# A change to a kernel

A Trainium2 kernel in raw Bass. Each change is traced through the code before it is run; then its result is given, and at the end why.

## The inputs

From the reference program:

~~~python
D_MODEL = 1024
BATCH = 1
SEQ = 512
DEPTH = 2
BLOCK_Q = 128
EPS = 1e-6
SB_HEADS = 8
SB_HEAD_DIM = 64
MLA_HEADS = 8
MLA_Q_LORA = 256
MLA_KV_LORA = 128
MLA_NOPE = 64
MLA_ROPE = 32
MLA_V = 64
ROPE_THETA = 10000.0
DSA_HEADS = 8
DSA_HEAD_DIM = 64
IDX_HEADS = 8
IDX_DIM = 32
TOPK_MAX = 256
REL_BUCKETS = 32
REL_MAX_DIST = 128
N_BRANCH = 3
BRANCH_WIDTH = 512
IN_SIZES = (SB_HEADS * SB_HEAD_DIM, SB_HEADS * SB_HEAD_DIM, SB_HEADS * SB_HEAD_DIM,
            MLA_Q_LORA, MLA_KV_LORA, MLA_ROPE,
            DSA_HEADS * DSA_HEAD_DIM, DSA_HEAD_DIM, DSA_HEAD_DIM,
            IDX_HEADS * IDX_DIM, IDX_DIM, IDX_HEADS,
            BRANCH_WIDTH, BRANCH_WIDTH, BRANCH_WIDTH,
            N_BRANCH * D_MODEL)
D_IN = sum(IN_SIZES)
kernel_name = 'hybrid_sb_mla_dsa_gated_block'
_gather_rows = jax.vmap(lambda a, i: a[i])
_drawn_inputs = setup_inputs
def setup_inputs(seed: int = 0) -> dict:
    key = jax.random.key(seed)
    ks = jax.random.split(key, 17)
    f32 = jnp.float32
    def nrm(k, shape, scale):
        return jax.random.normal(k, shape, f32) * scale
    def gain(k, shape):
        return 1.0 + 0.02 * jax.random.normal(k, shape, f32)
    x = jax.random.normal(ks[0], (BATCH, SEQ, D_MODEL), f32)
    offset = jax.random.randint(ks[1], (BATCH, 1), 0, 1024, dtype=jnp.int32)
    positions = offset + jnp.arange(SEQ, dtype=jnp.int32)[None, :]
    return {
        'x': x,
        'positions': positions,
        'norm_g': gain(ks[2], (DEPTH, D_MODEL)),
        'w_in': nrm(ks[3], (DEPTH, D_MODEL, D_IN), D_MODEL ** -0.5),
        'mla_q_norm_g': gain(ks[4], (DEPTH, MLA_Q_LORA)),
        'mla_kv_norm_g': gain(ks[5], (DEPTH, MLA_KV_LORA)),
        'mla_w_uq': nrm(ks[6], (DEPTH, MLA_Q_LORA, MLA_HEADS * (MLA_NOPE + MLA_ROPE)), MLA_Q_LORA ** -0.5),
        'mla_w_ukv': nrm(ks[7], (DEPTH, MLA_KV_LORA, MLA_HEADS * (MLA_NOPE + MLA_V)), MLA_KV_LORA ** -0.5),
        'mla_q_g': gain(ks[8], (DEPTH, MLA_NOPE + MLA_ROPE)),
        'mla_k_g': gain(ks[9], (DEPTH, MLA_NOPE + MLA_ROPE)),
        'dsa_q_g': gain(ks[10], (DEPTH, DSA_HEAD_DIM)),
        'dsa_k_g': gain(ks[11], (DEPTH, DSA_HEAD_DIM)),
        'rel_bias': nrm(ks[12], (REL_BUCKETS, DSA_HEADS), 0.5),
        'gate_b': nrm(ks[13], (DEPTH, N_BRANCH, D_MODEL), 0.02),
        'w_branch': nrm(ks[14], (DEPTH, N_BRANCH, BRANCH_WIDTH, D_MODEL), BRANCH_WIDTH ** -0.5),
        'w_out': nrm(ks[15], (DEPTH, D_MODEL, D_MODEL), D_MODEL ** -0.5),
    }
def setup_inputs(seed=0):
    import zlib
    import numpy as np
    out = dict(_drawn_inputs(seed))
    spreads = {}
    factors = {'norm_g': 3.956,
     'mla_q_norm_g': 8.0,
     'mla_kv_norm_g': 8.0,
     'mla_q_g': 8.0,
     'mla_k_g': 8.0,
     'dsa_q_g': 8.0,
     'dsa_k_g': 8.0,
     'gate_b': 8.0}
    for name, (base, spread) in spreads.items():
        noise = np.random.default_rng([zlib.crc32(name.encode()), seed]).standard_normal(out[name].shape)
        drawn = base * np.exp(spread * noise) if base else spread * noise
        out[name] = __import__('jax').numpy.asarray(drawn.astype(out[name].dtype))
    for name, factor in factors.items():
        out[name] = (out[name] * factor).astype(out[name].dtype)
    return out
~~~

## The kernel

This version passes the check below. Parts that the changes do not touch are left out, as marked.

~~~python
from contextlib import ExitStack
import math
import numpy as np
import concourse.bass as bass
from concourse import mybir
ALU = mybir.AluOpType
ACT = mybir.ActivationFunctionType
F32 = mybir.dt.float32
F32R = mybir.dt.float32r
BF16 = mybir.dt.bfloat16
I32 = mybir.dt.int32
AX_X = mybir.AxisListType.X
P = 128
D = 1024
S = 512
DEPTH = 2
KT = D // P
ST = S // P
HEADS = 8
# ... lines 20 to 27 left out
EPS = 1e-6
# ... lines 29 to 37 left out
SLAB = 264
# ... lines 39 to 42 left out
OFF = [P * (t * (t + 1) // 2) for t in range(ST)]
SOFF = [P * (t * ST - t * (t - 1) // 2) for t in range(ST)]
STRIPS = P * ST * (ST + 1) // 2
# ... lines 46 to 52 left out
def constants():
    r = np.arange(P)
    eye = np.eye(P)
# ... lines 56 to 73 left out
def slab_plan():
    plan = ["small", "ix_q", "sa_q0", "sa_q1", "sa_k0", "sa_k1", "sa_v0", "sa_v1",
            "ckv_dsk", "ds_q0", "ds_q1", "c_q", "uq", "ukv"]
# ... lines 77 to 82 left out
SLABS = slab_plan()
NS = len(SLABS)
SLAB_NO = {n: i for i, n in enumerate(SLABS)}
RAW, RING = 2, 2
N_SOFT = 2 * HEADS * ST
S_RING, T_RING = 2, 2
T_LAG, AV_LAG = 3, 5
# ... lines 90 to 95 stand in the diff
        self.sem, self.name, self.known = sem, name, known
        self.n, self.events = 0, {}
    def tick(self, *event, by=1):
        self.n += by
        self.events[event] = self.n
        return self.sem, by
    def at(self, *event):
        return self.sem, self.known[self.name][event] if self.name in self.known else 1
def build(nc, x, positions, norm_g, w_in, q_norm_g, kv_norm_g, w_uq, w_ukv, mla_q_g, mla_k_g,
          dsa_q_g, dsa_k_g, rel_bias, gate_b, w_branch, w_out, consts, out, bias_dram, known):
    signals = {}
    ctx = ExitStack()
    with ctx:
        def signal(name):
            signals[name] = Signal(ctx.enter_context(nc.semaphore(name)), name, known)
            return signals[name]
        arena_bytes = 207 * 1024
        arena_base = (nc.sbuf_base + 63) // 64 * 64
        ctx.enter_context(nc.sbuf_tensor("arena", [P, arena_bytes // 4], F32))
        base = arena_base
        cursor = [base]
        def place(name, shape, dt, at=None):
            size = int(np.prod(shape[1:])) * (2 if dt == BF16 else 4)
            size = (size + 31) // 32 * 32
            if at is None:
                at = cursor[0]
                cursor[0] += size
                assert cursor[0] <= base + arena_bytes, (name, cursor[0] - base)
            return nc.alloc_sbuf_tensor_at(name, shape, dt, offset=at), at + size
# ... lines 125 to 127 left out
        eye, suffix, all_later, ones, per_head, first_qk, big_eye_f, causal_f = (
# ... lines 129 to 135 left out
        gain = sb("gain", [P, N_GAINS + 3 * KT])
        gains = sb("gains", [P, DEPTH, N_GAINS + 3 * KT])
        stat = sb("stat", [P, 64])
        x_sb = sb("x_sb", [P, ST, D])
        h_hi = sb("h_hi", [P, KT, S], F32R)
        h_lo = sb("h_lo", [P, KT, S], F32R)
        raw = sb("raw", [P, RAW, KT * SLAB])
        w_hi = sb("w_hi", [P, RING, KT * SLAB], F32R)
# ... lines 144 to 151 stand in the diff
        ds_v = sb("ds_v", [P, ST, HD])
        ix_w = sb("ix_w", [P, ST, HEADS])
        score = sb("score", [P, STRIPS])
# ... lines 155 to 158 left out
        sa_v_at = cursor[0]
        sa_v = sb("sa_v", [P, ST, BW])
        q_head, at = place("q_head", [P, 2, S], F32, sa_q_at)
        k_head, at = place("k_head", [P, 2, S], F32, at)
        q_sq, at = place("q_sq", [P, S], F32, at)
        q_rs, at = place("q_rs", [P, S], F32, at)
        k_rs, at = place("k_rs", [P, S], F32, at)
        v_b = place("v_b", [P, ST, BW], F32, sa_v_at)[0]
        y_dsa = place("y_dsa", [P, 4, S], F32, sa_v_at)[0]
# ... lines 168 to 172 left out
        bias = place("bias", [P, 2, STRIPS], F32, lora_at)[0]
# ... lines 174 to 178 left out
        soft, at = place("soft", [P, 3, S], F32, tmp_at)
        sp, at = place("sp", [P, 2, STRIPS], F32, at)
        gain_row = place("gain_row", [P, D], F32, at)[0]
        stick_a, end = place("stick_a", [P, 2, S], F32, at)
        probs, at = place("probs", [P, PR, S], F32, tmp_at)
        probs_t, at = place("probs_t", [P, PTR, S], F32, at)
        ix_q, at = place("ix_q_sb", [P, 2, S], F32, tmp_at)
        ix_k, at = place("ix_k_sb", [P, S], F32, at)
        ix_relu, at = place("ix_relu", [P, 3, S], F32, at)
        cursor[0] = end
        assert cursor[0] <= base + arena_bytes, cursor[0] - base
        br_hi, at = place("br_hi", [P, 4, S], F32R, u_at)
        br_lo, at = place("br_lo", [P, 4, S], F32R, at)
        merged, at = place("merged", [P, KT, S], F32, at)
        assert at <= sa_v_at, (at, sa_v_at)
        gate, at = place("gate", [P, 4, S], F32, sa_v_at + 4 * S * 4)
# ... lines 195 to 200 stand in the diff
        edge = place("edge", [P, P], F32, u_at + 4096)[0]
        step = place("step", [P, 4, P // 4], F32, u_at + 8192)[0]
        step_f = place("step_w", [P, 32], F32, u_at + 10240)[0]
        prev_f = place("prev_w", [P, 32], F32, u_at + 11264)[0]
        reach = place("reach", [P, 8, S], F32, y_at)[0]
        bias_out = place("bias_out", [P, 2, S], F32, u_at + 12288)[0]
        ang = place("ang", [P, S], F32, u_at + 16384)[0]
        turns = place("turns", [P, S], F32, u_at + 18432)[0]
        bank = [ctx.enter_context(nc.psum_tensor(f"bank{i}", [P, S], F32)) for i in range(8)]
# ... lines 210 to 212 left out
        x_in = signal("x_in")
        setup_dve = signal("setup_dve")
        cos_done = signal("cos_done")
        reach_ready = signal("reach_ready")
        bias_mm = signal("bias_mm")
# ... lines 218 to 224 stand in the diff
        hi_ready = signal("hi_ready")
        x_stat = signal("x_stat")
        dve_stat = signal("dve_stat")
        xn_ready = signal("xn_ready")
        x_turned = signal("x_turned")
        h_hi_done = signal("h_hi_done")
        h_lo_done = signal("h_lo_done")
        dense = signal("dense")
        act_evac = signal("act_evac")
        dve_evac = signal("dve_evac")
# ... lines 235 to 262 left out
        up_gated = signal("up_gated")
        merge = signal("merge")
        merged_hi = signal("merged_hi")
# ... lines 266 to 277 stand in the diff
        dense_tiles = (["ix_k", "k_pe"] + [f"nat{s}" for s in range(ST)] + ["ix_q0", "ix_q1"]
                       + [f"sa_q{j}" for j in range(4)] + [f"sa_k{j}" for j in range(4)]
                       + ["c_kv", "ds_k"] + [f"ds_q{j}" for j in range(4)] + ["c_q0", "c_q1"]
# ... lines 281 to 297 left out
        def hslab(name, kt, a, b, hi=True, width=2 * P):
            t = w_hi if hi else w_lo
            return t[:, SLAB_NO[name] % RING, kt * width + a:kt * width + b]
        def br_split(e, l, n, m):
# ... lines 302 to 305 left out
            e.copy(br_hi[:, m, :], yt).then_inc(*merged_hi.tick("br", n, m))
# ... lines 307 to 310 left out
        def _(sp_eng):
            e = sp_eng
            e.dma_start(mats[:], consts).then_inc(*consts_in.tick("mats", by=16))
            e.dma_start(pos_i[:], positions[0:1, :].to_broadcast([P, S])).then_inc(*pos_in.tick("pos", by=16))
            e.wait_ge(*setup_dve.at("steps_zero"))
            for qq in range(4):
                e.dma_start(step_f[32 * qq:32 * qq + 32, 8 * qq:8 * qq + 8], rel_bias).then_inc(*pos_in.tick("rb", qq, by=16))
                e.dma_start(prev_f[32 * qq + 1:32 * qq + 32, 8 * qq:8 * qq + 8],
                            rel_bias[0:BUCKETS - 1, :]).then_inc(*pos_in.tick("rbp", qq, by=16))
            for s in range(ST):
                e.dma_start(x_sb[:, s, :], x[0, s * P:(s + 1) * P, :]).then_inc(*x_in.tick("x", s, by=16))
            for G in range(S // 16):
                w = P * (G // 8 + 1)
                e.wait_ge(*bias_evac.at(G))
                e.dma_start(bias_dram[:, 16 * G:16 * G + 16, 0:w].rearrange("h q k -> q h k"),
                            bias_out[:, G % 2, 0:w]).then_inc(*bias_stored[G % 2].tick(G, by=16))
            def pieces(name, l):
                slot = raw[:, SLAB_NO[name] % RAW, :]
                wl = w_in[l].rearrange("(c p) n -> p c n", p=P)
                def cols(view, a, col, n):
                    return view[:, :, a:a + n], wl[:, :, col:col + n]
                v8 = slot[:, 0:KT * SLAB].rearrange("p (c n) -> p c n", c=KT)
                v256 = slot[:, 0:KT * 2 * P].rearrange("p (c n) -> p c n", c=KT)
                v512 = slot[:, 0:4 * S].rearrange("p (c n) -> p c n", c=4)
                if name == "small":
                    return ([cols(v8, 32 * i, COL["ix_k"], 32) for i in range(4)]
                            + [cols(v8, 128, COL["ds_v"], HD), cols(v8, 192, COL["k_pe"], 32),
                               cols(v8, 224, COL["k_pe"] + 16, 16), cols(v8, 240, COL["k_pe"], 16),
                               cols(v8, 256, COL["ix_w"], HEADS)])
                if name == "ckv_dsk":
                    return [cols(v256, 0, COL["c_kv"], P), cols(v256, P, COL["ds_k"], HD),
                            cols(v256, P + HD, COL["ds_k"], HD)]
                if name == "uq":
                    v = slot[:, 0:2 * 8 * P].rearrange("p (c h n) -> p c h n", c=2, h=HEADS)
                    src = w_uq[l].rearrange("(c p) (h n) -> p c h n", p=P, h=HEADS)
                    return [r for c in range(2) for r in (
                        (v[:, c, :, 0:QK], src[:, c, :, :]),
                        (v[:, c, :, QK:QK + 16], src[:, c, :, NOPE + 16:QK]),
                        (v[:, c, :, QK + 16:P], src[:, c, :, NOPE:NOPE + 16]))]
                if name == "ukv":
                    return [(slot[:, 0:HEADS * P], w_ukv[l])]
                if name.startswith("sa_v"):
                    j = int(name[-1])
                    return [(v512, wl[:, 4 * j:4 * j + 4, COL["sa_v"]:COL["sa_v"] + BW])]
                if name.startswith("up"):
                    n, half = int(name[2]), int(name[4])
                    return [(v512, w_branch[l, n].rearrange("(c p) n -> p c n", p=P)[:, :, half * S:(half + 1) * S])]
                if name.startswith("out"):
                    c, j = int(name[3]), int(name[5])
                    return [(v512, w_out[l].rearrange("(c p) n -> p c n", p=P)[:, 4 * j:4 * j + 4, c * S:(c + 1) * S])]
                if name[0] in "zg":
                    n, j = int(name[1]), int(name[3])
                    col = COL[name[0]] + n * (BW if name[0] == "z" else D) + 2 * P * j
                elif name in ("ix_q", "c_q"):
                    col = COL[name]
# ... lines 366 to 385 stand in the diff
                for h in range(HEADS):
                    if h >= 2:
                        e.wait_ge(*row_max.at(N_SOFT // 2 + 4 * (h - 2) + ST - 1))
                    else:
                        e.wait_ge(*dense.at(f"kh{HEADS - 1}"))
                    for t in range(ST):
                        e.dma_start(bias[:, h % 2, OFF[t]:OFF[t] + P * (t + 1)],
                                    bias_dram[h, t * P:(t + 1) * P, 0:P * (t + 1)]
# ... lines 394 to 400 stand in the diff
                e.dma_start(out[0, s * P:(s + 1) * P, :], x_sb[:, s, :]).then_inc(stored.sem, 16)
            e.wait_ge(stored.sem, 16 * ST)
        def slab_size(name):
            if name == "small":
                return KT * SLAB
            if name == "ukv":
                return HEADS * P
            return KT * 2 * P
        def last_use(name):
            if name == "small":
# ... lines 411 to 419 left out
            if name == "ukv":
# ... lines 421 to 423 left out
            if name.startswith("out"):
                return out_mm, (int(name[3]), int(name[5]), ST - 1)
# ... lines 426 to 430 left out
        def wait_ring_slot(e, name):
            s = SLAB_NO[name]
            if s >= RING:
                sig, event = last_use(SLABS[s - RING])
                e.wait_ge(*sig.at(*event))
# ... lines 436 to 442 stand in the diff
        def split_lo(e, name, part=None):
            s, n = SLAB_NO[name], slab_size(name)
            a, b = (0, n) if part is None else (part * n // 2, (part + 1) * n // 2)
            e.wait_ge(*hi_ready.at(name, part or 0))
            e.tensor_tensor(w_lo[:, s % RING, a:b], raw[:, s % RAW, a:b],
                            w_hi[:, s % RING, a:b].bitcast(F32), ALU.subtract).then_inc(*lo_signal(name).tick(name))
# ... lines 449 to 456 left out
        def _(pe):
            pe.wait_ge(*consts_in.at("mats"))
            for G in range(S // 16):
# ... lines 460 to 462 left out
                for g4 in range(4):
# ... lines 464 to 467 left out
                    mm.then_inc(*bias_mm.tick(g))
            meet(pe, 1)
            with pe.Fori(0, DEPTH) as l:
                def use(name):
                    pe.wait_ge(*lo_signal(name).at(name))
# ... lines 473 to 486 left out
                    b = tile_bank(tile)
                    return three(b[0:m, :], [(hslab(name, k, a, a + m, True, width), hslab(name, k, a, a + m, False, width),
                                              h_hi[:, k, :], h_lo[:, k, :]) for k in range(KT)])
# ... lines 490 to 505 stand in the diff
                    b = tile_bank(f"nat{s}")
                    q = slice(s * P, (s + 1) * P)
                    mm = three(b[:, 0:136], [(h_hi[:, k, q], h_lo[:, k, q], hslab("small", k, P, SLAB, True, SLAB),
                                              hslab("small", k, P, SLAB, False, SLAB)) for k in range(KT)])
                    mm.then_inc(*dense.tick(f"nat{s}"))
                use("ix_q")
# ... lines 512 to 521 left out
                for part in ("sa_q", "sa_k"):
                    for j in range(4):
                        if j % 2 == 0:
                            use(f"{part}{j // 2}")
                        project(f"{part}{j}", f"{part}{j // 2}", (j % 2) * P, P).then_inc(*dense.tick(f"{part}{j}"))
# ... lines 527 to 586 left out
                        pe.wait_ge(*act_evac.at(tile + "sq"))
# ... lines 588 to 610 left out
                ukv = [w[:, SLAB_NO["ukv"] % RING, 0:HEADS * P].rearrange("p (h n) -> p h n", h=HEADS) for w in (w_hi, w_lo)]
# ... lines 612 to 727 left out
                pe.wait_ge(*merge.at("lo", KT - 1))
                for c in range(2):
                    for j in range(2):
                        use(f"out{c}_{j}")
                        for s in range(ST):
                            if j == 0 and c == 1:
                                pe.wait_ge(*x_new.at(0, s))
                            elif j == 0 and s < 2:
# ... lines 736 to 738 left out
                            three(bank[2 + s][:, :],
                                  [(m_hi[:, 4 * j + k, q], m_lo[:, 4 * j + k, q], hslab(name, k, 0, S, True, S),
                                    hslab(name, k, 0, S, False, S)) for k in range(4)],
                                  start=j == 0, stop=j == 1).then_inc(*out_mm.tick(c, j, s))
# ... lines 743 to 748 stand in the diff
                                ).then_inc(*gains_in.tick(i, rows.start, by=16))
                column(0, slice(0, P), kv_norm_g)
                column(1, slice(0, P), q_norm_g[:, 0:P])
# ... lines 752 to 759 left out
                for ll in range(DEPTH):
                    for n in range(3):
                        e.dma_start(gains[:, ll, N_GAINS + 8 * n:N_GAINS + 8 + 8 * n],
                                    gate_b[ll, n].rearrange("(m p) -> p m", p=P)
                                    ).then_inc(*gains_in.tick("b", ll, n, by=16))
            e.wait_ge(*setup_dve.at("angle"))
            e.activation(ang[64:P, :], turns[64:P, :], ACT.Sin).then_inc(*cos_done.tick("sin"))
            for G in range(S // 16):
                w = P * (G // 8 + 1)
                e.wait_ge(*bias_mm.at(4 * G + 3))
                if G >= 2:
# ... lines 771 to 794 stand in the diff
                units = [(h, t) for h in range(HEADS) for t in range(1, ST)]
                for u, (h, t) in enumerate(units):
                    w = P * (t + 1)
# ... lines 798 to 800 left out
                    e.activation(ix_relu[:, u % 3, 0:w], bank[2 + u % 4][:, 0:w], ACT.Relu, scale=IDX_DIM ** -0.5
                                 ).then_inc(*ix_relu_done.tick(u))
                hi(3)
                nxt = 4
                for part, dst in (("sa_q", sa_q), ("sa_k", sa_k)):
                    for j in range(4):
                        e.wait_ge(*dense.at(f"{part}{j}"))
                        e.copy(dst[:, j, :], dbank(f"{part}{j}")[:, :]).then_inc(*act_evac.tick(f"{part}{j}"))
                        if j % 2:
                            hi(nxt)
                            nxt += 1
                hi(8)
                for s in range(ST):
                    e.wait_ge(*dense.at("sa_v", 1, s))
                    e.copy(sa_v[:, s, :], bank[2 + s][:, :]).then_inc(*act_evac.tick("sa_v", s))
                hi(9)
                def rs_of(tile, n, dst, scale=1.0):
                    e.wait_ge(*norm_sum.at(tile))
                    e.activation(dst, bank[NORM][:, :], ACT.Ln, bias=stat[:, 60:61], scale=1.0 / n
                                 ).then_inc(*act_evac.tick(tile + "ln"))
                    e.wait_ge(*act_evac.at(tile + "ln"))
                    b = 0.0 if scale == 1.0 else stat[:, 61:62] if scale == HD ** -0.5 else stat[:, 62:63]
                    e.activation(dst, dst, ACT.Exp, scale=-0.5, bias=b).then_inc(*act_evac.tick(tile + "rs"))
                units = [(h, kt) for h in range(HEADS) for kt in reversed(range(ST))]
                fill = ["c_kv", "ds_k", "ds_q0", "ds_q1", "ds_q2", "ds_q3", "c_q0", "c_q1"]
                for i in range(len(units) + 5):
                    if i < len(units):
# ... lines 828 to 830 left out
                        e.activation(v, v, ACT.Exp).then_inc(*stick_exp.tick("exp", i))
                        e.wait_ge(*stick_exp.at("exp", i))
                        e.activation(v, v, ACT.Ln, bias=1.0).then_inc(*stick_exp.tick("ln", i))
                    k = i // 4
                    if i % 4 == 1 and k < len(fill):
# ... lines 836 to 839 left out
                        e.activation(norm_sq[:, :], dbank(tile)[:, :], ACT.Square).then_inc(*act_evac.tick(tile + "sq"))
# ... lines 841 to 851 left out
                    if i == 4:
                        e.wait_ge(*dve_evac.at("c_kv"))
                        e.copy(ckv_hi[:, :], norm_out[:, :]).then_inc(*act_evac.tick("ckv_hi"))
                    if i == 33:
                        for c in range(2):
                            e.wait_ge(*dve_evac.at(f"c_q{c}"))
                            e.copy(cq_hi[:, c, :], cq_out[c][:, :]).then_inc(*act_evac.tick(f"cq_hi{c}"))
# ... lines 859 to 866 left out
                for s in range(ST):
# ... lines 868 to 870 left out
                    e.copy(v_b[:, s, :], dbank(f"v_b{s}")[:, :]).then_inc(*act_evac.tick(f"v_b{s}"))
# ... lines 872 to 888 left out
                def exp_of(u):
# ... lines 890 to 894 left out
                    dst = probs[:, u % PR, 0:w]
                    e.activation(dst, s_bank(u)[:, 0:w] if br == "mla" else dst, ACT.Exp, bias=stat[:, 16 + u % 4:17 + u % 4],
                                 accum_out=stat[:, 20 + u % 4:21 + u % 4]).then_inc(*probs_exp.tick(u))
# ... lines 898 to 902 left out
                for i in range(N_SOFT + AV_LAG + 1):
                    u = i - AV_LAG - 1
                    if 0 <= u and u % 8 == 7:
                        e.wait_ge(*pv_done.at("soft", u))
                        pair = u // 8
                        dst = y[:, 4 + pair, :] if pair < 4 else y_dsa[:, pair - 4, :]
                        e.copy(dst, bank[Y][:, :]).then_inc(*y_out["mla" if pair < 4 else "dsa"].tick(pair % 4))
# ... lines 910 to 921 left out
                    if 0 <= u < N_SOFT and soft_units[u][0] == "dsa":
# ... lines 923 to 925 left out
                        e.copy(probs_t[:, u % PTR, 0:w], t_bank(u)[:, 0:w]).then_inc(*probs_t_ready["dsa"].tick(u))
# ... lines 927 to 932 left out
                for n in range(3):
# ... lines 934 to 945 left out
                    for half in range(2):
                        for m in range(4):
# ... lines 948 to 952 left out
                            e.activation(gate[:, m, :], dbank(f"g{n}_{mm}")[:, :], ACT.Sigmoid,
                                         bias=gain[:, N_GAINS + g:N_GAINS + 1 + g]).then_inc(*gate_sig.tick(f"g{n}_{mm}"))
                            if m % 2:
                                hi(nxt)
                                nxt += 1
                        if n == 2:
                            for m in range(4 * half, 4 * half + 4):
                                e.wait_ge(*merge.at("sum", 16 + m))
                                e.copy(m_hi[:, m, :], merged[:, m, :]).then_inc(*merged_hi.tick(m))
# ... lines 962 to 971 stand in the diff
            e.memset(step_f[:, :], 0.0).then_inc(*setup_dve.tick("z0"))
            e.memset(prev_f[:, :], 0.0).then_inc(*setup_dve.tick("steps_zero"))
            e.memset(stat[:, 60:61], EPS).then_inc(*setup_dve.tick("c0"))
            e.memset(stat[:, 61:62], math.log(HD ** -0.5)).then_inc(*setup_dve.tick("c1"))
            e.memset(stat[:, 62:63], math.log(QK ** -0.5)).then_inc(*setup_dve.tick("c2"))
            e.wait_ge(*consts_in.at("mats"))
            e.tensor_copy(big_eye[:, :], big_eye_f).then_inc(*setup_dve.tick("be"))
            e.tensor_copy(causal[:, :], causal_f).then_inc(*setup_dve.tick("ca"))
            e.wait_ge(*pos_in.at("rbp", 3))
            e.tensor_copy(pos_f[:, :], pos_i[:, :]).then_inc(*setup_dve.tick("pos"))
            e.tensor_tensor(step_f[:, :], step_f[:, :], prev_f[:, :], ALU.subtract).then_inc(*setup_dve.tick("steps"))
            e.wait_ge(*setup_dve.at("steps"))
            for qq in range(4):
                r = slice(32 * qq, 32 * qq + 32)
                e.tensor_scalar(edge[r, :], pos_f[r, qq:S:4], thr[r, :], None, ALU.subtract).then_inc(*setup_dve.tick("edge", qq))
            hi_rows = slice(64, P)
            e.tensor_scalar(ang[hi_rows, :], pos_f[hi_rows, :], inv_freq[hi_rows, :], None, ALU.mult).then_inc(*setup_dve.tick("a0"))
            e.wait_ge(*setup_dve.at("a0"))
# ... lines 990 to 993 left out
            e.tensor_scalar(stat[hi_rows, 58:59], phase[hi_rows, :], 1.0 / tau, None, ALU.mult).then_inc(*setup_dve.tick("ph"))
            e.wait_ge(*setup_dve.at("ph"))
            magic = 1.5 * 2.0 ** 23
            e.tensor_scalar(turns[hi_rows, :], ang[hi_rows, :], 1.0 / tau, stat[hi_rows, 58:59], ALU.mult, ALU.add).then_inc(*setup_dve.tick("t0"))
            e.wait_ge(*setup_dve.at("t0"))
            e.tensor_scalar(turns[hi_rows, :], turns[hi_rows, :], magic, None, ALU.add).then_inc(*setup_dve.tick("t1"))
            e.wait_ge(*setup_dve.at("t1"))
            e.tensor_scalar(turns[hi_rows, :], turns[hi_rows, :], magic, None, ALU.subtract).then_inc(*setup_dve.tick("t2"))
            e.wait_ge(*setup_dve.at("t2"))
            for i, c in enumerate((c1, c2, c3)):
                e.scalar_tensor_tensor(ang[hi_rows, :], turns[hi_rows, :], -c, ang[hi_rows, :], ALU.mult, ALU.add
                                       ).then_inc(*setup_dve.tick("r", i))
                e.wait_ge(*setup_dve.at("r", i))
            e.tensor_scalar(ang[hi_rows, :], ang[hi_rows, :], phase[hi_rows, :], 3.1415925, ALU.add, ALU.min).then_inc(*setup_dve.tick("r3"))
            e.wait_ge(*setup_dve.at("r3"))
            e.tensor_scalar(turns[hi_rows, :], ang[hi_rows, :], -3.1415925, None, ALU.max).then_inc(*setup_dve.tick("angle"))
            e.wait_ge(*cos_done.at("sin"))
            e.tensor_scalar(cos_sin[hi_rows, :], ang[hi_rows, :], sign[hi_rows, :], None, ALU.mult).then_inc(*setup_dve.tick("cs"))
            for g in range(S // 4):
                w = P * (g // 32 + 1)
                if g >= 8:
                    e.wait_ge(*bias_mm.at(g - 8))
                e.tensor_scalar(reach[:, g % 8, 0:w], pos_f[:, 0:w], edge[:, g:g + 1], None, ALU.is_le
# ... lines 1017 to 1027 stand in the diff
                e.tensor_tensor(t, t, v, ALU.mult).then_inc(*dve_stat.tick("t1"))
                e.wait_ge(*dve_stat.at("t1"))
                e.tensor_scalar(t, t, -0.5, 1.5, ALU.mult, ALU.add).then_inc(*dve_stat.tick("t2"))
# ... lines 1031 to 1053 stand in the diff
                b = dbank("k_pe")
                e.scalar_tensor_tensor(k_rope[64:96, :], b[64:96, :], gain[64:96, 4:5], cos_sin[64:96, :],
                                       ALU.mult, ALU.mult).then_inc(*dve_evac.tick("kr0"))
                e.scalar_tensor_tensor(norm_out[64:96, :], b[96:P, :], gain[96:P, 4:5], cos_sin[96:P, :],
                                       ALU.mult, ALU.mult).then_inc(*dve_evac.tick("k_pe"))
                e.wait_ge(*dve_evac.at("k_pe"))
                e.tensor_tensor(k_rope[96:P, :], k_rope[64:96, :], norm_out[64:96, :], ALU.add).then_inc(*dve_evac.tick("kr1"))
                e.tensor_tensor(k_rope[64:96, :], k_rope[64:96, :], norm_out[64:96, :], ALU.add).then_inc(*dve_evac.tick("kr"))
                for s in range(ST):
# ... lines 1063 to 1065 left out
                    e.tensor_scalar(ix_w[:, s, :], b[:, P:P + HEADS], HEADS ** -0.5, None, ALU.mult
# ... lines 1067 to 1071 left out
                for u, (h, t) in enumerate(units):
                    w = P * (t + 1)
                    dst, src, wt = score[:, OFF[t]:OFF[t] + w], ix_relu[:, u % 3, 0:w], ix_w[:, t, h:h + 1]
                    e.wait_ge(*ix_relu_done.at(u))
                    if h == 0:
                        e.tensor_scalar(dst, src, wt, None, ALU.mult).then_inc(*score_sum.tick(u))
                    else:
                        e.wait_ge(*score_sum.at(u - 3))
                        e.scalar_tensor_tensor(dst, src, wt, dst, ALU.mult, ALU.add).then_inc(*score_sum.tick(u))
                for rnd in range(TOPK // 8):
                    for t in range(1, ST):
                        row, best = score[:, OFF[t]:OFF[t] + P * (t + 1)], stat[:, 32 + 8 * (t - 1):40 + 8 * (t - 1)]
# ... lines 1084 to 1087 left out
                        e.max(best, row).then_inc(*topk.tick("max", rnd, t))
                    for t in range(1, ST):
                        row, best = score[:, OFF[t]:OFF[t] + P * (t + 1)], stat[:, 32 + 8 * (t - 1):40 + 8 * (t - 1)]
                        e.wait_ge(*topk.at("max", rnd, t))
                        e.match_replace(row, best, row, TAKEN).then_inc(*topk.tick("replace", rnd, t))
# ... lines 1093 to 1104 left out
                for i in range(len(units) + 5):
# ... lines 1106 to 1116 left out
                    if 0 <= i - 1 < len(units):
# ... lines 1118 to 1120 left out
                        e.wait_ge(*stick_exp.at("ln", u))
                        if h >= 2:
                            e.wait_ge(*stick_sum.at(4 * (h - 2) + 3))
                        e.scalar_tensor_tensor(sp[:, h % 2, SOFF[kt]:SOFF[kt] + w], bank[2 + u % 4][:, 0:w], STICK_SCALE,
                                               soft[:, u % 3, 0:w], ALU.mult, ALU.max).then_inc(*stick_sp.tick(u))
                    k = i // 4
                    if i % 4 == 3 and k < len(fill) and fill[k] != "c_q0":
                        tile = fill[k]
                        e.wait_ge(*act_evac.at(tile + "rs"))
# ... lines 1130 to 1155 left out
                def inverse(u):
# ... lines 1157 to 1159 left out
                    e.reciprocal(stat[:, 24 + u % 4:25 + u % 4], stat[:, 20 + u % 4:21 + u % 4]).then_inc(*row_inv.tick(u))
                head_q(0)
                head_k(0)
                for i in range(N_SOFT + T_LAG):
                    if i < N_SOFT:
# ... lines 1165 to 1173 left out
                        else:
# ... lines 1175 to 1178 left out
                            e.tensor_tensor_reduce(out=probs[:, i % PR, 0:w], in0=s_bank(i)[:, 0:w],
                                                   in1=bias[:, h % 2, OFF[t]:OFF[t] + w], scale=1.0, scalar=TAKEN,
                                                   op0=ALU.add, op1=ALU.max, accum_out=top).then_inc(*row_max.tick("max", i))
                            e.wait_ge(*row_max.at("max", i))
                            e.tensor_scalar(negated, top, -1.0, None, ALU.mult).then_inc(*row_max.tick(i))
# ... lines 1184 to 1198 left out
                for n in range(3):
                    for m in range(4):
# ... lines 1201 to 1204 left out
                        e.tensor_tensor(zs, zs, dbank(tile)[:, :], ALU.mult).then_inc(*branch.tick(tile + "z"))
# ... lines 1206 to 1210 left out
                        e.tensor_tensor(yt, yt, zs, ALU.mult).then_inc(*branch.tick(tile + "y"))
                        e.wait_ge(*merged_hi.at("br", n, m))
                        e.tensor_tensor(br_lo[:, m, :], yt, br_hi[:, m, :].bitcast(F32), ALU.subtract
                                        ).then_inc(*branch.tick(tile + "lo"))
                    for half in range(2):
                        for m in range(4 * half, 4 * half + 4):
# ... lines 1217 to 1219 left out
                            if n == 0:
                                e.tensor_tensor(merged[:, m, :], gate[:, m % 4, :], b[:, :], ALU.mult).then_inc(*merge.tick("sum", ups))
                            else:
                                g = gate[:, m % 4, :]
                                e.tensor_tensor(g, g, b[:, :], ALU.mult).then_inc(*up_gated.tick(ups))
                                e.wait_ge(*up_gated.at(ups))
                                e.tensor_tensor(merged[:, m, :], merged[:, m, :], g, ALU.add).then_inc(*merge.tick("sum", ups))
                            ups += 1
                        if n == 2:
                            for m in range(4 * half, 4 * half + 4):
                                e.wait_ge(*merged_hi.at(m))
                                e.tensor_tensor(m_lo[:, m, :], merged[:, m, :], m_hi[:, m, :].bitcast(F32), ALU.subtract
                                                ).then_inc(*merge.tick("lo", m))
                for c in range(2):
                    for s in range(ST):
# ... lines 1235 to 1248 stand in the diff
                for t in range(1, ST):
                    e.wait_ge(*score_sum.at(n_ix - 4 + t))
                    d = score[:, OFF[t] + P * t:OFF[t] + P * (t + 1)]
                    e.affine_select(out=d, in_=d, pattern=[[-1, P]], compare_op=ALU.is_ge, fill=MASKED, base=0,
                                    channel_multiplier=1).then_inc(*score_masked.tick(t))
                for s in range(3, 10):
                    lo(s)
                units = [(h, kt) for h in range(HEADS) for kt in reversed(range(ST))]
                for i in range(len(units) + 4):
# ... lines 1258 to 1274 left out
                    if i == 34:
                        for c in range(2):
                            e.wait_ge(*act_evac.at(f"cq_hi{c}"))
                            e.tensor_tensor(cq_lo[:, c, :], cq_out[c][:, :], cq_hi[:, c, :].bitcast(F32), ALU.subtract
                                            ).then_inc(*pool_work.tick(f"c_q{c}lo"))
                def rope_k(h):
                    e.wait_ge(*act_evac.at(f"kh{h}rs"))
# ... lines 1282 to 1288 left out
                for i in range(N_SOFT + 1):
                    if i:
# ... lines 1291 to 1293 left out
                        e.tensor_scalar(probs[:, u % PR, 0:w], probs[:, u % PR, 0:w], stat[:, 24 + u % 4:25 + u % 4], 1.0,
                                        ALU.mult, ALU.mult).then_inc(*probs_normed.tick(u))
# ... lines 1296 to 1300 left out
                            e.wait_ge(*pool_work.at(f"kh{h + 1}rope"))
                    if i == SPLIT_Z:
                        lo(SLAB_NO["z0_0"])
# ... lines 1304 to 1309 stand in the diff
        "mla_q_g", "mla_k_g", "dsa_q_g", "dsa_k_g", "rel_bias", "gate_b", "w_branch", "w_out"]
def program(nc, arrays, known):
    args = [nc.dram_tensor(n, a.shape, mybir.dt.from_np(a.dtype), kind="ExternalInput").ap() for n, a in arrays.items()]
    out = nc.dram_tensor("out_dram", (1, S, D), F32, kind="ExternalOutput").ap()
# ... lines 1314 to 1325 left out
~~~

## The check

Each version is built for the chip and then run in the instruction-level simulator with its race detector on. The run must end, and the outputs must be finite and agree with the reference within bounds. A version can fail by a data race, a semaphore race, a deadlock, NaN or inf, wrong values, a read of memory that it has not written, or a refusal by the build. The simulator fills memory that was never written with NaN and refuses most reads of bytes that still belong to an earlier tile.

## Change 1, to the kernel above

~~~diff
--- before.py
+++ after.py
@@ -90,6 +90,7 @@
 DVE_SLABS = SLABS[10:14]
 PR, PTR = 4, 4
 SPLIT_Z = N_SOFT // 2 + 4
+FIRST_LOADS = 10
 N_GAINS = 7
 class Signal:
     def __init__(self, sem, name, known):
@@ -144,8 +145,6 @@
         w_lo = sb("w_lo", [P, RING, KT * SLAB], F32R)
         y_at = cursor[0]
         y = sb("y", [P, 8, S])
-        xn = place("xn", [P, 2, D], F32, y_at)[0]
-        x_sq = place("x_sq", [P, D], F32, y_at + 8192)[0]
         u_at = cursor[0]
         ds_q = sb("ds_q", [P, 4, S])
         ds_k = sb("ds_k", [P, S])
@@ -195,6 +194,8 @@
         z_sig, at = place("z_sig", [P, 2, S], F32, at)
         m_lo, at = place("m_lo", [P, KT, S], F32R, at)
         assert at <= base + arena_bytes, at - base
+        xn = place("xn", [P, ST, D], F32, u_at)[0]
+        x_sq = place("x_sq", [P, D], F32, sa_v_at + 4 * S * 4)[0]
         m_hi = place("m_hi", [P, KT, S], F32R, y_at)[0]
         pos_i = place("pos_i", [P, S], I32, u_at)[0]
         pos_f = place("pos_f", [P, S], F32, u_at + 2048)[0]
@@ -218,7 +219,7 @@
         bias_evac = signal("bias_evac")
         bias_stored = [signal(f"bias_stored{i}") for i in range(2)]
         gains_in = signal("gains_in")
-        gain_row_in = signal("gain_row_in")
+        setup_stored = signal("setup_stored")
         raw_in = [signal(f"raw_in{i}") for i in range(RAW)]
         raw_used = signal("raw_used")
         dve_split = signal("dve_split")
@@ -266,12 +267,14 @@
         out_mm = signal("out_mm")
         x_new = signal("x_new")
         stored = signal("stored")
+        first_in = [ctx.enter_context(nc.semaphore(f"first_in{i}")) for i in range(2)]
         arrived = ctx.enter_context(nc.semaphore("arrived"))
         cleared = ctx.enter_context(nc.semaphore("cleared"))
+        numbers = sorted(s.sem.num for s in signals.values())
+        assert numbers == list(range(numbers[0], numbers[-1] + 1))
         def clear_signals(e):
             e.sem_clear(arrived)
-            for s in signals.values():
-                e.sem_clear(s.sem)
+            e.sem_clear(range(numbers[0], numbers[-1] + 1))
         def meet(e, n):
             e.drain().then_inc(arrived, 1)
             e.wait_ge(cleared, n)
@@ -366,20 +369,37 @@
                 else:
                     col = COL[name[:-1]] + 2 * P * int(name[-1])
                 return [cols(v256, 0, col, 2 * P)]
+            def load_first(l):
+                n = 1
+                e.dma_start(gain_row[:], norm_g[bass.ds(l, 1), :].to_broadcast([P, D])).then_inc(first_in[0], 16)
+                for name in SLABS[:RAW]:
+                    for dst, src in pieces(name, l):
+                        if name == SLABS[0]:
+                            n += 1
+                        e.dma_start(dst, src).then_inc(first_in[SLAB_NO[name]], 16)
+                return n
+            def first_loaded(e):
+                e.wait_ge(first_in[1], 16 * len(pieces(SLABS[1], 0)))
+                e.sem_clear(first_in[1])
+                e.sem_clear(first_in[0])
+            load_first(0)
             for i in range(2):
                 e.wait_ge(*bias_stored[i].at(S // 16 - 2 + i))
+            e.sem_inc(*setup_stored.tick("all"))
             e.wait_ge(arrived, 4)
+            first_loaded(e)
             clear_signals(e)
             e.sem_inc(cleared, 1)
             with e.Fori(0, DEPTH) as l:
                 def load(name):
-                    if SLAB_NO[name] >= RAW:
+                    if SLAB_NO[name] >= 2 * RAW:
                         last = SLABS[SLAB_NO[name] - RAW]
                         e.wait_ge(*lo_signal(last).at(last))
+                    elif name == SLABS[RAW + 1]:
+                        e.wait_ge(*raw_used.at(SLABS[1]))
                     for dst, src in pieces(name, l):
                         e.dma_start(dst, src).then_inc(*raw_in[SLAB_NO[name] % RAW].tick(name, by=16))
-                e.dma_start(gain_row[:], norm_g[bass.ds(l, 1), :].to_broadcast([P, D])).then_inc(*gain_row_in.tick("row", by=16))
-                for name in SLABS[:SLAB_NO["ukv"] + 1]:
+                for name in SLABS[RAW:SLAB_NO["ukv"] + 1]:
                     load(name)
                 load("z0_0")
                 load("z0_1")
@@ -394,7 +414,11 @@
                                     ).then_inc(*bias_in[h % 2].tick(h, by=16))
                 for name in SLABS[SLAB_NO["z0_1"] + 1:]:
                     load(name)
+                for name in SLABS[-RAW:]:
+                    e.wait_ge(*raw_used.at(name))
+                load_first((l + 1) % DEPTH)
                 e.wait_ge(arrived, 4)
+                first_loaded(e)
                 clear_signals(e)
                 e.sem_inc(cleared, 1)
             for s in range(ST):
@@ -436,7 +460,7 @@
         def split_hi(e, name, part=None):
             s, n = SLAB_NO[name], slab_size(name)
             a, b = (0, n) if part is None else (part * n // 2, (part + 1) * n // 2)
-            if not part:
+            if not part and s >= RAW:
                 e.wait_ge(*raw_in[s % RAW].at(name))
                 wait_ring_slot(e, name)
             e.copy(w_hi[:, s % RING, a:b], raw[:, s % RAW, a:b]).then_inc(*hi_ready.tick(name, part or 0))
@@ -490,16 +514,13 @@
                 for s in range(ST):
                     for j in range(2):
                         i = 2 * s + j
-                        if j == 0:
-                            pe.wait_ge(*xn_ready.at(s))
                         if i >= 2:
                             pe.wait_ge(*h_lo_done.at(i - 2))
                         for k in range(4):
                             mm = pe.transpose(bank[i % 2][:, k * P:(k + 1) * P],
-                                              xn[:, s % 2, (4 * j + k) * P:(4 * j + k + 1) * P], eye)
+                                              xn[:, s, (4 * j + k) * P:(4 * j + k + 1) * P], eye)
                         mm.then_inc(*x_turned.tick(i))
                 pe.wait_ge(*h_lo_done.at(7))
-                use("small")
                 project("ix_k", "small", 0, P, SLAB).then_inc(*dense.tick("ix_k"))
                 project("k_pe", "small", P, P, SLAB).then_inc(*dense.tick("k_pe"))
                 for s in range(ST):
@@ -743,6 +764,21 @@
                 meet(pe, l + 2)
         @block.scalar
         def _(e):
+            def next_start(e, setup=False):
+                for s in range(ST):
+                    e.wait_ge(*(x_in.at("x", ST - 1) if setup else x_new.at(1, s)))
+                    e.activation(x_sq[:, :], x_sb[:, s, :], ACT.Square, accum_out=stat[:, s:s + 1]
+                                 ).then_inc(*x_stat.tick("sq", s))
+                    e.wait_ge(*x_stat.at("sq", s))
+                e.activation(stat[:, 4:8], stat[:, 0:4], ACT.Ln, bias=stat[:, 60:61], scale=1.0 / D).then_inc(*x_stat.tick("ln"))
+                e.wait_ge(*x_stat.at("ln"))
+                e.activation(stat[:, 8:12], stat[:, 4:8], ACT.Exp, scale=-0.5).then_inc(*x_stat.tick("rs"))
+            def first_hi(e, setup=False):
+                e.wait_ge(first_in[0], 16 * FIRST_LOADS)
+                if not setup:
+                    e.wait_ge(*out_mm.at(1, 0, ST - 1))
+                n = slab_size(SLABS[0])
+                e.copy(w_hi[:, 0, 0:n], raw[:, 0, 0:n]).then_inc(*hi_ready.tick("first"))
             with nc.allow_non_contiguous_dma(reason="one gain per partition, once"):
                 def column(i, rows, src):
                     e.dma_start(gains[rows, :, i:i + 1], src.rearrange("l (p o) -> p l o", o=1)
@@ -771,24 +807,18 @@
                     e.wait_ge(*bias_stored[G % 2].at(G - 2))
                 e.copy(bias_out[:, G % 2, 0:w], bank[G % 2][:, 0:w]).then_inc(*bias_evac.tick(G))
             e.preload_act_table_set("natural_log_exp_and_others")
+            next_start(e, True)
+            first_hi(e, True)
             meet(e, 1)
             with e.Fori(0, DEPTH) as l:
                 def hi(s, part=None):
                     split_hi(e, SLABS[s], part)
-                hi(0)
-                for s in range(ST):
-                    e.activation(x_sq[:, :], x_sb[:, s, :], ACT.Square, accum_out=stat[:, s:s + 1]
-                                 ).then_inc(*x_stat.tick("sq", s))
-                    e.wait_ge(*x_stat.at("sq", s))
-                e.activation(stat[:, 4:8], stat[:, 0:4], ACT.Ln, bias=stat[:, 60:61], scale=1.0 / D).then_inc(*x_stat.tick("ln"))
-                e.wait_ge(*x_stat.at("ln"))
-                e.activation(stat[:, 8:12], stat[:, 4:8], ACT.Exp, scale=-0.5).then_inc(*x_stat.tick("rs"))
+                hi(1)
                 for i in range(2 * ST):
                     s, j = i // 2, i % 2
                     e.wait_ge(*x_turned.at(i))
                     e.copy(h_hi[:, 4 * j:4 * j + 4, s * P:(s + 1) * P],
                            bank[i % 2][:, :].rearrange("p (k q) -> p k q", k=4)).then_inc(*h_hi_done.tick(i))
-                hi(1)
                 e.wait_ge(*dense.at("k_pe"))
                 e.activation(k_sq[64:96, :], dbank("k_pe")[64:96, :], ACT.Square).then_inc(*act_evac.tick("k_pe"))
                 hi(2)
@@ -962,10 +992,12 @@
                         if nxt < NS:
                             hi(nxt)
                             nxt += 1
+                e.preload_act_table_set("natural_log_exp_and_others")
                 while nxt < NS:
                     hi(nxt)
                     nxt += 1
-                e.preload_act_table_set("natural_log_exp_and_others")
+                first_hi(e)
+                next_start(e)
                 meet(e, l + 2)
         @block.vector
         def _(e):
@@ -1017,11 +1049,9 @@
                                 ).then_inc(*reach_ready.tick(g))
             e.wait_ge(*gains_in.at("b", DEPTH - 1, 2))
             e.wait_ge(*x_in.at("x", ST - 1))
-            meet(e, 1)
-            with e.Fori(0, DEPTH) as l:
+            def next_start(e):
                 v, t, r0, r = (stat[:, i:i + 4] for i in (24, 28, 8, 12))
                 e.wait_ge(*x_stat.at("rs"))
-                e.tensor_copy(gain[:, :], gains[:, l, :]).then_inc(*dve_stat.tick("gain"))
                 e.tensor_scalar(v, stat[:, 0:4], 1.0 / D, EPS, ALU.mult, ALU.add).then_inc(*dve_stat.tick("v"))
                 e.tensor_tensor(t, r0, r0, ALU.mult).then_inc(*dve_stat.tick("t0"))
                 e.wait_ge(*dve_stat.at("t0"))
@@ -1031,23 +1061,24 @@
                 e.wait_ge(*dve_stat.at("t2"))
                 e.tensor_tensor(r, r0, t, ALU.mult).then_inc(*dve_stat.tick("r"))
                 e.wait_ge(*dve_stat.at("r"))
-                e.wait_ge(*gain_row_in.at("row"))
+                e.wait_ge(first_in[0], 16 * FIRST_LOADS)
+                for s in range(ST):
+                    e.scalar_tensor_tensor(xn[:, s, :], x_sb[:, s, :], r[:, s:s + 1], gain_row[:, :],
+                                           ALU.mult, ALU.mult).then_inc(*xn_ready.tick(s))
+            e.wait_ge(*bias_mm.at(S // 4 - 1))
+            e.wait_ge(*setup_stored.at("all"))
+            next_start(e)
+            meet(e, 1)
+            with e.Fori(0, DEPTH) as l:
+                e.tensor_copy(gain[:, :], gains[:, l, :]).then_inc(*dve_stat.tick("gain"))
                 def h_lo_of(i):
                     s, j = i // 2, i % 2
                     e.wait_ge(*h_hi_done.at(i))
                     cols = (slice(None), slice(4 * j, 4 * j + 4), slice(s * P, (s + 1) * P))
                     e.tensor_tensor(h_lo[cols], bank[i % 2][:, :].rearrange("p (k q) -> p k q", k=4),
                                     h_hi[cols].bitcast(F32), ALU.subtract).then_inc(*h_lo_done.tick(i))
-                for s in range(ST):
-                    if s >= 2:
-                        e.wait_ge(*x_turned.at(2 * (s - 2) + 1))
-                    e.scalar_tensor_tensor(xn[:, s % 2, :], x_sb[:, s, :], r[:, s:s + 1], gain_row[:, :],
-                                           ALU.mult, ALU.mult).then_inc(*xn_ready.tick(s))
-                    if s:
-                        h_lo_of(2 * s - 2)
-                        h_lo_of(2 * s - 1)
-                h_lo_of(2 * ST - 2)
-                h_lo_of(2 * ST - 1)
+                for i in range(2 * ST):
+                    h_lo_of(i)
                 e.wait_ge(*dense.at("ix_k"))
                 e.tensor_copy(ix_k[:, :], dbank("ix_k")[:, :]).then_inc(*dve_evac.tick("ix_k"))
                 e.wait_ge(*act_evac.at("k_pe"))
@@ -1235,14 +1266,20 @@
                         e.wait_ge(*out_mm.at(c, 1, s))
                         xs = x_sb[:, s, c * S:(c + 1) * S]
                         e.tensor_tensor(xs, xs, bank[2 + s][:, :], ALU.add).then_inc(*x_new.tick(c, s))
+                next_start(e)
                 meet(e, l + 2)
         @block.gpsimd
         def _(e):
+            def first_lo(e):
+                n = slab_size(SLABS[0])
+                e.wait_ge(*hi_ready.at("first"))
+                e.tensor_tensor(w_lo[:, 0, 0:n], raw[:, 0, 0:n], w_hi[:, 0, 0:n].bitcast(F32), ALU.subtract
+                                ).then_inc(*raw_used.tick("first"))
+            first_lo(e)
             meet(e, 1)
             with e.Fori(0, DEPTH) as l:
                 def lo(s):
                     split_lo(e, SLABS[s])
-                lo(0)
                 lo(1)
                 lo(2)
                 n_ix = 3 * HEADS
@@ -1304,6 +1341,7 @@
                         lo(SLAB_NO["z0_1"])
                 for s in range(SLAB_NO["z0_1"] + 1, NS):
                     lo(s)
+                first_lo(e)
                 meet(e, l + 2)
     return {n: s.events for n, s in signals.items()}
 _INS = ["x", "positions", "norm_g", "w_in", "mla_q_norm_g", "mla_kv_norm_g", "mla_w_uq", "mla_w_ukv",
~~~

### Trace

1. Hunks in order.
- Constants: adds `FIRST_LOADS = 10`.
- Placement: `xn` grows from two to four rows of D and moves from `y_at` to `u_at`. `x_sq` moves to `sa_v_at + 4 * S * 4`.
- Signals: `gain_row_in` goes and `setup_stored` comes.
- Semaphores: two raw `first_in` semaphores are added, and the clear becomes one range over `numbers`.
- SP: `load_first` and `first_loaded` are added. Slabs 0 and 1 plus `gain_row` are fetched in setup and at each trip's end. The `load` waits are changed.
- `split_hi`: the raw and ring waits apply only for `s >= RAW`.
- PE: loses `xn_ready` and `use("small")`, and indexes `xn[:, s, ...]`.
- ACT: `next_start` and `first_hi` run once before `meet(e, 1)` and once at the end of the loop body.
- DVE: `next_start` likewise; `h_lo_of` becomes a plain loop.
- Pool: `first_lo` runs in both places; `lo(0)` is removed.

2. Load count: does 10 match? "small" returns 4 `ix_k` pieces, then `ds_v`, `k_pe`, two `k_pe` halves and `ix_w`, which is 9. With `gain_row` that is 10, so `first_in[0]` reaches 160. "ix_q" is one piece, so `first_in[1]` reaches 16, which is the value `first_loaded` waits for. Both are full multiples of 16, as the Trainium skill (DMA page) requires for data to have landed. ACT and DVE wait for 160 before their drains increment `arrived`, and SP clears only after `arrived` reaches 4. The count closes.

3. Space and aliases. `xn` is 4 * 1024 * 4 = 16384 bytes at `u_at`. `br_hi` and `br_lo` take 8192 each there, so `xn` ends exactly where `merged` starts. Could a matmul still read `br_lo` when `xn` is written? DVE has waited on `out_mm.at(c, 1, s)` for all c and s, and PE issued those after the branch matmuls; the Trainium skill states that MATMULs complete in program order. `x_sq` is 4096 bytes at the start of `gate`. Its last readers are DVE adds into `merged` that precede the residual adds, and ACT waits on `x_new.at(1, s)`. In setup `xn` covers `pos_i`, `pos_f`, `edge`, `step` and part of `bias_out`; DVE waits for the last `bias_mm` and for `setup_stored`. `gain_row` starts at 6144 + 10240 = 16384 above `tmp_at`, while `probs` and `probs_t` end at 16384, so it shares bytes only with `stick_a`, which is used long before. These close.

4. Raw slots. Slab 2 uses raw slot 0, whose old contents were read by `first_lo` before Pool reached `meet`. Slab 3 uses slot 1 and waits on `raw_used.at(SLABS[1])`. Slab 4 waits on slab 2's lo. For the reload at the trip's end SP waits on `raw_used` of the last two slabs. `hi(1)` has no raw wait, but SP waited for `first_in[1]` before incrementing `cleared`. Placement is ordered.

5. Ring slot 0 at the end of a trip. `first_hi` overwrites `w_hi[:, 0]` after `out_mm.at(1, 0, ST - 1)`, the last use of the `out1_0` slab. The slab plan's tail is left out, so its slot parity is not printed; with 14 + 24 + 4 = 42 slabs by the names used, `out1_0` would be slab 40, in slot 0. Nothing more rests on this.

6. Semaphore values. Five Signals now tick both before `meet(e, 1)` and inside the loop: `x_stat`, `dve_stat`, `xn_ready`, `hi_ready` and `raw_used`. How are their numbers assigned? `tick` does `self.n += by` and `self.events[event] = self.n`. `at` returns `known[self.name][event]`, one value per event name. The known table comes from `return {n: s.events ...}`. Does anything return `n` to 0 between setup and loop? `clear_signals` clears hardware semaphores only. `meet` is a drain, an increment and a wait. `Signal` is printed in full and has no reset. The lines around `meet(e, 1)` on ACT, DVE and Pool show none either.

7. `x_stat` by hand. Tracing ACT's setup call gives `("sq", 0..3)` = 1, 2, 3, 4, then `("ln",)` = 5 and `("rs",)` = 6. The Fori body is traced next, with its `next_start(e)` at the end, on the same object: `("sq", 0..3)` = 7, 8, 9, 10, `("ln",)` = 11, `("rs",)` = 12. The same keys are overwritten, so the table holds 7 to 12.

8. Running setup with that table. ACT issues the Square for s = 0, which raises `x_stat` from 0 to 1. The next line is `e.wait_ge(*x_stat.at("sq", s))`, which is `x_stat >= 7`. The only producers of `x_stat` are ACT's own later instructions, behind this wait. It holds at 1 and ACT stops. It never reaches `first_hi` or its drain.

9. The others follow. DVE's setup `next_start` waits for `x_stat >= 12`. Pool's `first_lo` waits for `hi_ready` at "first", which ACT never raises. SP waits for `arrived >= 4` and gets at most PE's increment, so `cleared` stays 0.

10. Could the old kernel have met the same thing? Its printed setup signals (among them `setup_dve`, `cos_done`, `bias_mm`, `bias_evac`, `reach_ready`, `gains_in`) do not tick in the printed loop lines, while `x_stat`, `dve_stat` and `hi_ready` ticked only in the loop. One counter per signal then matched a semaphore cleared before each trip. The change breaks that separation. Even past setup, `hi(1)` would be numbered after the setup tick of `hi_ready`, while the hardware count restarted from 0.

11. Could the omitted lines 1314 to 1325 rescue it? They may build twice to fill `known`, but a single value per key cannot be 1 in setup without a different counter, and the printed counter gives 7.

12. Could something fail earlier? `(l + 1) % DEPTH` on a loop value and `sem_clear` of a range depend on the builder, and no printed line shows a refusal. The contiguity assert holds if semaphores are numbered in creation order, since `first_in` is made after all signals. No unordered access was found before ACT's wait. The certain fault, on every schedule, is ACT waiting for `x_stat >= 7` after raising it to 1. The forecast is a hang in setup.

Verdict before the run: it deadlocks (chance of passing: 4 in 100).

### Result

The version deadlocked.

~~~text
DeadlockException: Deadlock detected!
simulate(): machine quiescent with 11 timeline(s) still parked — deadlock:
  Core 0: ACT waits for an instruction of its own.
  The program has branches, so an instruction said to be still to come may never run.
  Core 0: ACT is stuck at I-4394 (EventSemaphore, just before kernel.py:770): x_stat (Sem117) is 1 and must be >= 7. ACT I-4395 (Activation, kernel.py:770) would add 1, but comes 1 instruction after this wait, on the same engine; 10 more instructions would add to it.
  Core 0: PL is stuck at I-7220 (TensorTensor, kernel.py:1276): hi_ready (Sem116) is 0 and must be >= 47. ACT I-4407 (TensorCopy, kernel.py:781) would add 1, but comes 8 instructions after I-4394, where ACT is stuck; 46 more instructions would add to it.
  Core 0: SP is stuck at I-214 (EventSemaphore, just before kernel.py:383): arrived (Sem166) is 1 and must be >= 4. PL I-7221 (Drain, just after kernel.py:1276) would add 1, but comes 1 instruction after I-7220, where PL is stuck; 6 more instructions would add to it.
  Core 0: PE is stuc
~~~

## Trying a fix

Steps 6 to 8 found it: `x_stat` is 1 at ACT's `x_stat >= 7`; Pool's `hi_ready >= 47` is the same slip. Setup needs its own counters, also for `dve_stat`, `raw_used` and the unwaited `xn_ready`. Separate signals leave loop numbering intact. The message is cut at PE.

~~~diff
--- before.py
+++ after.py
@@ -221,4 +221,9 @@
         gains_in = signal("gains_in")
         setup_stored = signal("setup_stored")
+        first_x = signal("first_x")
+        first_dve = signal("first_dve")
+        first_xn = signal("first_xn")
+        first_hi_done = signal("first_hi_done")
+        first_lo_done = signal("first_lo_done")
         raw_in = [signal(f"raw_in{i}") for i in range(RAW)]
         raw_used = signal("raw_used")
@@ -765,5 +770,5 @@
         @block.scalar
         def _(e):
-            def next_start(e, setup=False):
+            def next_start(e, setup=False, x_stat=x_stat):
                 for s in range(ST):
                     e.wait_ge(*(x_in.at("x", ST - 1) if setup else x_new.at(1, s)))
@@ -774,5 +779,5 @@
                 e.wait_ge(*x_stat.at("ln"))
                 e.activation(stat[:, 8:12], stat[:, 4:8], ACT.Exp, scale=-0.5).then_inc(*x_stat.tick("rs"))
-            def first_hi(e, setup=False):
+            def first_hi(e, setup=False, hi_ready=hi_ready):
                 e.wait_ge(first_in[0], 16 * FIRST_LOADS)
                 if not setup:
@@ -808,6 +813,6 @@
                 e.copy(bias_out[:, G % 2, 0:w], bank[G % 2][:, 0:w]).then_inc(*bias_evac.tick(G))
             e.preload_act_table_set("natural_log_exp_and_others")
-            next_start(e, True)
-            first_hi(e, True)
+            next_start(e, True, first_x)
+            first_hi(e, True, first_hi_done)
             meet(e, 1)
             with e.Fori(0, DEPTH) as l:
@@ -1050,5 +1055,5 @@
             e.wait_ge(*gains_in.at("b", DEPTH - 1, 2))
             e.wait_ge(*x_in.at("x", ST - 1))
-            def next_start(e):
+            def next_start(e, x_stat=x_stat, dve_stat=dve_stat, xn_ready=xn_ready):
                 v, t, r0, r = (stat[:, i:i + 4] for i in (24, 28, 8, 12))
                 e.wait_ge(*x_stat.at("rs"))
@@ -1068,5 +1073,5 @@
             e.wait_ge(*bias_mm.at(S // 4 - 1))
             e.wait_ge(*setup_stored.at("all"))
-            next_start(e)
+            next_start(e, first_x, first_dve, first_xn)
             meet(e, 1)
             with e.Fori(0, DEPTH) as l:
@@ -1271,10 +1276,10 @@
         @block.gpsimd
         def _(e):
-            def first_lo(e):
+            def first_lo(e, hi_ready=hi_ready, raw_used=raw_used):
                 n = slab_size(SLABS[0])
                 e.wait_ge(*hi_ready.at("first"))
                 e.tensor_tensor(w_lo[:, 0, 0:n], raw[:, 0, 0:n], w_hi[:, 0, 0:n].bitcast(F32), ALU.subtract
                                 ).then_inc(*raw_used.tick("first"))
-            first_lo(e)
+            first_lo(e, first_hi_done, first_lo_done)
             meet(e, 1)
             with e.Fori(0, DEPTH) as l:
~~~

Setup now counts on five signals of its own, so `first_x` waits for 1 to 6, and the loop's five signals start at zero in every trip. Five more semaphores stay inside the cleared range. The deadlock hid the whole loop: the early `gain_row` load may overlap `m_lo`, since left-out lines set `tmp_at`, and other aliases were never run. That leaves a moderate risk. Chance of passing: 72 in 100.

The patched version passed the check.

The run confirms that separate setup signals end the deadlock and that the whole program then passes; it was not run on a chip. The patch cures the fault, keeps the early loads and adds no wait. The `m_lo` overlap in the forecast guessed at left-out lines; the passing run showed no such race. `first_xn` and `first_lo_done` have no printed waiter, and no run tested them alone. `first_lo_done` keeps the setup tick out of the numbers that SP's waits on `raw_used` use. No printed line of the changed kernel waits on `xn_ready`, so the statement above that setup needs a counter for it goes too far.

## Why change 1 failed

The deciding rule is the code's: `events` holds one value per name, and a signal's `n` runs on from setup into the loop, while the hardware count restarts at the clear. Before the change the same Square and wait were safe, because `x_stat` ticked only inside the loop, where each trip starts from cleared semaphores. A chip should hang too, since every increment still missing comes after the wait on ACT's own in-order stream; not run.

The trace in hindsight. The forecast was right, and steps 6 to 8 decided it. Step 3 is false in "part of `bias_out`": `bias_out` is 2 * 512 * 4 = 4096 bytes at 12288, so it ends at 16384 and lies wholly inside `xn`. Step 3 also rested on left-out lines, which set `tmp_at`, when it said that `gain_row` shares bytes only with `stick_a`. Step 5 leaned on the left-out slab plan, and step 11 guessed at left-out lines. The results settle step 12's doubts about the builder: both versions were built, and the patched version ran through the loop. Step 10's second fault, the loop numbers of `hi_ready` shifted by the setup tick, is absent from the patched version, where `first_hi_done` carries that tick.

To carry over. When a helper that ticks a build-time signal counter is called both in setup and in a loop body whose semaphores are cleared between trips, recount every event that a wait uses from the last clear, and check that the one value kept for its name is the count that this wait needs.
